# A change to a kernel

A Trainium2 kernel in raw Bass. Each change is traced through the code before it is run; then its result is given, and at the end why.

## The inputs

From the reference program:

~~~python
D_MODEL = 1024
BATCH = 1
SEQ = 256
DEPTH = 2
HEAD_DIM = 64
GRID_W = 64
Q_BLOCK = 128
EPS = 1e-6
NEG_BIG = -1e30
F_MIN = 1e-6
A_HEADS = 6
A_KV_HEADS = 2
ROPE_THETA = 10000.0
B_HEADS = 4
B_KEY_DIM = 64
B_CHUNK = 64
C_HEADS = 6
C_KV_HEADS = 2
C_BRANCHES = ((128, 1), (512, 4), (2048, 16))
D_FF = 2816
CONV_W = 3
A_W = A_HEADS * HEAD_DIM
B_W = B_HEADS * HEAD_DIM
B_K = B_HEADS * B_KEY_DIM
C_W = C_HEADS * HEAD_DIM
MIX_W = A_W + B_W + C_W
SPLITS = (A_W, A_KV_HEADS * HEAD_DIM, A_KV_HEADS * HEAD_DIM,
          B_K, B_K, B_K, B_W, B_W,
          C_W, C_KV_HEADS * HEAD_DIM, C_KV_HEADS * HEAD_DIM)
IN_W = sum(SPLITS)
CONV_CH = 512
CONV_K = 3
FOX_HEADS = 8
FOX_WIDTH = FOX_HEADS * HEAD_DIM
EVEN_IN = 3 * CONV_CH + 3 * FOX_WIDTH + FOX_HEADS
NSA_GROUPS = 4
NSA_HPG = 4
NSA_HEADS = NSA_GROUPS * NSA_HPG
NSA_WIDTH = NSA_HEADS * HEAD_DIM
NSA_KV = NSA_GROUPS * HEAD_DIM
CMP_LEN = 32
CMP_STRIDE = 16
SLC_LEN = 64
SLC_TOPN = 16
WINDOW = 512
SLC_QCHUNK = 16
def setup_inputs(seed=0):
    out = dict(first_inputs(seed))
    for name, value in second_inputs(seed + 1).items():
        if name != "x":
            out[name + "_2"] = value
    return out
def setup_inputs(seed=0):
    import zlib
    import numpy as np
    out = dict(_drawn_inputs(seed))
    spreads = {}
    factors = {'norm_g': 4.089,
     'a_q_norm': 8.0,
     'a_k_norm': 8.0,
     'b_out_norm': 8.0,
     'c_q_norm': 8.0,
     'c_k_norm': 8.0,
     'conv_b': 5.767,
     'ada_b_2': 5.015,
     'norm_g_2': 2.739,
     'even_q_g_2': 56.248,
     'even_k_g_2': 56.525,
     'odd_b_gate_2': 64.0,
     'odd_q_g_2': 47.817,
     'odd_k_g_2': 43.206,
     'odd_cmp_pos_2': 50.295,
     'rel_table_2': 26.28,
     'even_b_f_2': 30.912,
     'odd_cmp_w1_2': 3.312,
     'odd_cmp_w2_2': 2.738,
     'peer_w_q_2': 3.102,
     'peer_keys_2': 3.149,
     'peer_u_2': 3.807,
     'peer_v_2': 3.122}
    for name, (base, spread) in spreads.items():
        noise = np.random.default_rng([zlib.crc32(name.encode()), seed]).standard_normal(out[name].shape)
        drawn = base * np.exp(spread * noise) if base else spread * noise
        out[name] = jnp.asarray(drawn.astype(out[name].dtype))
    for name, factor in factors.items():
        out[name] = (out[name] * factor).astype(out[name].dtype)
    return out
~~~

## The kernel

This version passes the check below. Parts that the changes do not touch are left out, as marked.

~~~python
import math
from contextlib import ExitStack
import numpy as np
import concourse.bass as bass
from concourse import mybir
F32 = mybir.dt.float32
BF16 = mybir.dt.bfloat16
U32 = mybir.dt.uint32
ALU = mybir.AluOpType
ACT = mybir.ActivationFunctionType
AX = mybir.AxisListType
P = 128
D = 1024
T = 256
HD = 64
DC = D // P
TT = T // P
# ... lines 18 to 22 left out
FC = FF // P
GRID_W = 64
SCALE = HD ** -0.5
UNIT = 1024
RING = 8
ADA_RING = 4
ADA = 6 * DC
N_CMP, CMP_LEN, CMP_STRIDE = 15, 32, 16
NSA_H, REL_BUCKETS, REL_MAX = 16, 32, 128
PH, NK, TOPK = 8, 128, 16
U_IN, U_OUT, U_UP, U_DOWN = 22, DC, 2 * FC, FC
# ... lines 34 to 38 left out
B_PEER = (B_FOX + U_FOX + U_PQ, B_FOX + U_FOX + U_PQ + 2 * NK + U_NSA + U_PQ)
B_NSA = B_PEER[0] + 2 * NK
# ... lines 41 to 46 stand in the diff
SET_ROWS = [PH * TOPK * n // P for _, n in SETS]
NR = sum(SET_ROWS)
ROWS = 5
GATES = ND // 4
GPG = GATES // (NG // 2)
def columns():
    at, n = {}, 0
# ... lines 54 to 61 left out
    for name, k in (("png", 4 * DC), ("fcw", 12), ("fq", 1), ("fk_lo", 1), ("fk_hi", 1), ("bf", 1),
                    ("nq", 1), ("nkc_lo", 1), ("nkc_hi", 1), ("nks_lo", 1), ("nks_hi", 1), ("nkw_lo", 1), ("nkw_hi", 1),
                    ("bgate", 48), ("pos", 2 * CMP_LEN)):
        at[name] = n
        n += k
    return at, n
COL, N_COL = columns()
# ... lines 69 to 75 stand in the diff
N_ALIBI, N_LM, N_CAUSAL = 6 * 384, 7 * P, 384
def constants():
    out = np.zeros((P, N_CONST), np.float32)
    put = lambda name, v: out[:, CONST[name][0]:CONST[name][1]].__setitem__(slice(None), v)
# ... lines 80 to 83 left out
    rot = np.zeros((P, P))
# ... lines 85 to 92 left out
    row, col = (t // GRID_W).astype(np.float32), (t % GRID_W).astype(np.float32)
# ... lines 94 to 107 left out
        sel[h, h, :] = -1.0
    put("sel8", sel.reshape(P, -1))
# ... lines 110 to 115 stand in the diff
    p = np.arange(P)
    x = np.arange(384)
# ... lines 118 to 139 left out
    A = np.asarray
# ... lines 141 to 151 left out
        def put(name, v):
            v = v if v.ndim == 2 else v[:, None]
            par[:v.shape[0], COL[name, l]:COL[name, l] + v.shape[1]] = v
# ... lines 155 to 165 left out
    def put(name, v):
        v = v if v.ndim == 2 else v[:, None]
        par[:v.shape[0], COL[name]:COL[name] + v.shape[1]] = v
# ... lines 169 to 176 left out
    pos = g["odd_cmp_pos_2"][0]
# ... lines 178 to 219 left out
    kv = w[:, 1024:1024 + 6 * 256]
# ... lines 221 to 254 left out
def build(nc, io, out):
    ctx = ExitStack()
    with ctx:
        sb = lambda name, shape, dt=F32: ctx.enter_context(nc.sbuf_tensor(name, shape, dt))
        sems = {}
        def sem(name):
            if name not in sems:
                sems[name] = ctx.enter_context(nc.semaphore(name))
            return sems[name]
        ring = sb("ring", [P, RING, DC, P])
        xT = sb("xT", [P, DC, T])
        hT = sb("hT", [P, DC, T])
# ... lines 267 to 279 left out
        extra = sb("extra", [P, 2 * UNIT])
        arena = sb("arena", [P, 128 * T])
        top = [0]
        def place(*shape):
            n = int(np.prod(shape))
            v = arena[:, top[0]:top[0] + n]
            top[0] += n
            assert top[0] <= 128 * T, top[0]
            if len(shape) == 1:
                return v
            names = "abcde"[:len(shape)]
            return v.rearrange(f"p ({' '.join(names)}) -> p {' '.join(names)}", **dict(zip(names[1:], shape[1:])))
        const = lambda name: consts[:, CONST[name][0]:CONST[name][1]]
        ident, ones, blk, rot = const("ident"), const("ones"), const("blk"), const("rot")
        cos, sin, iota, half, lvl = const("cos"), const("sin"), const("iota"), const("half"), const("lvl")
        sel8 = const("sel8").rearrange("p (h m) -> p h m", h=8)
        cmask = const("cmask").rearrange("p (t n) -> p t n", t=TT)
        def col(name, l=None, k=0, n=1):
            at = COL[name if l is None else (name, l)] + k
            return params[:, at:at + n]
# ... lines 300 to 312 left out
        after_levels, top[0] = top[0], levels
# ... lines 314 to 318 left out
        top[0] = after_levels
# ... lines 320 to 333 left out
        top[0] = mixers
# ... lines 335 to 337 left out
        top[0] = levels
        ada_first = [place(D) for _ in range(6)]
        top[0] = mixers
# ... lines 341 to 343 left out
        top[0] = mixers
# ... lines 345 to 347 left out
        kzF = place(4, 2, T)
        vF = place(4, TT, 2, P)
# ... lines 350 to 356 stand in the diff
        Vc = place(2, 4, P)
        top[0] = 0
# ... lines 359 to 367 left out
        gates = place(TT, 48)
# ... lines 369 to 371 left out
        acts = arena[:, 0:NK * ND].rearrange("p (j t) -> p j t", t=ND)
        acts_g = arena[:, 0:NK * ND].rearrange("p (g k t) -> p g k t", k=RING, t=ND)
        rows = arena[:, NK * ND:NK * ND + ROWS * 2 * D].rearrange("p (b x) -> p b x", b=ROWS)
        tail = NK * ND + ROWS * 2 * D
# ... lines 376 to 394 stand in the diff
        chT = sb("chT", [P, 5, ND])
        keysb = sb("keysb", [P, 2 * NK])
# ... lines 397 to 403 stand in the diff
        row_gate = keysb[:, NR:2 * NR]
        dist = [b[:, 0:2 * P].bitcast(BF16).rearrange("p (t x) -> p t x", t=4) for b in (std, rstd)]
        HALF = NK // 2
        PARTS = 3
# ... lines 408 to 413 stand in the diff
        four = ctx.enter_context(nc.psum_tensor("banks", [P, 2048], F32))
        banks = [four[:, 512 * i:512 * (i + 1)] for i in range(4)]
        gate_banks = [[lev[k][:, :] for k in range(2)], [four[:, 1024 * k:1024 * (k + 1)] for k in range(2)]]
        S = lambda u: lev[0][:, 512 * (u % 2):512 * (u % 2) + 512].rearrange("p (h k) -> p h k", h=2)
# ... lines 418 to 420 left out
        def plan(name, n, first=0):
# ... lines 422 to 452 left out
        beside = {3: [("kc", 1, 0), ("vc", 2, 0)], 4: [("statK", 1, 0)], 6: [("statN", 4, 0)], 8: [("statN", 2, 4)],
                  10: [("cs", 2, 0)], 9: [("ct", 1, 0)]}
# ... lines 455 to 468 left out
        freed = lambda *j: (sem(f"freed{job[j] % 4}"), job[j] // 4 + 1)
# ... lines 470 to 487 left out
        def nsa_units():
            us = []
            for c in range(8):
                g2, j = c // 4, c % 4
                for t in range(TT):
                    for br in range(2):
                        at = (8 * g2 + j) * 3 + 1 + br
                        us.append(Unit(rawQ[:, c, t * P:(t + 1) * P], kzN[:, br, g2], vN[:, br, g2],
# ... lines 496 to 498 left out
                                       first=br == 0, last=br == 1))
# ... lines 500 to 508 left out
            return sem("exp_ready"), 2 * (u + 1)
        ADA_TURNS = [[24] + [2] * FC + [6] * 4, [0] + [2] * FC + [6] * 4]
# ... lines 511 to 518 stand in the diff
        row_set = lambda k: 0 if k < SET_ROWS[0] else 1
        ex = ctx.enter_context(nc.Block())
        def counter(eng, chain):
            n = {}
            def seq(ins, signal=chain, value=None):
                if value is None:
                    n[signal] = n.get(signal, 0) + 1
                    ins.then_inc(sem(signal), 1)
                    eng.wait_ge(sem(signal), n[signal])
                else:
                    ins.then_inc(signal, 1)
                    eng.wait_ge(signal, value)
            return seq
        @ex.sync
        def _(sp):
# ... lines 534 to 603 left out
        def _(pe):
            state = {"unit": -1, "pending": False}
            def mm(o, lhsT, rhs, start=True, stop=True, signal=None, **kw):
                ins = nc.tensor.matmul(o, lhsT, rhs, start=start, stop=stop, **kw)
                if signal is not None:
                    ins.then_inc(signal, 1)
                elif state["pending"]:
                    ins.then_inc(sem("units_used"), 1)
                    state["pending"] = False
# ... lines 613 to 712 left out
            for l in range(DEPTH):
# ... lines 714 to 767 left out
                for k in range(4):
                    b = open_job("down", l, k)
                    for j in range(2):
                        for c in range(FC):
                            at = (2 * k + j) * FC + c
# ... lines 773 to 794 left out
                    scores(k)
            def experts(p):
# ... lines 797 to 809 stand in the diff
                    pe.wait_ge(sem("hot_cols"), g * (2 * GPG) + (q + 1))
                    pe.wait_ge(sem("gates_used"), g * (2 * GPG) + (q + 1))
                    for t in range(4):
                        for i in range(PARTS):
                            ins = nc.tensor.matmul(gate_banks[half][k % 2][:, t * 256:t * 256 + HALF], hot_r[:, k % 2, t],
# ... lines 815 to 825 stand in the diff
                            if k % 2 == 0:
                                pe.wait_ge(sem("act_freed"), g * (4 * n) + ((p * NG + g0) * 4 + k // 2 + 1))
                            for c in range(DC):
                                ins = nc.tensor.matmul(banks[k // 2 % 4][:, (k % 2) * ND:(k % 2 + 1) * ND],
                                                       ring[:, u % RING, c], hT[:, c, NS:T], start=c == 0, stop=c == DC - 1)
                                if c == 0:
# ... lines 832 to 853 stand in the diff
                for b in range(4):
                    nc.tensor.matmul(lev[b // 2][:, (b % 2) * 512:(b % 2 + 1) * 512], zero[:, :], consts[:, 0:512],
                                     start=True, stop=True)
                base2 = B_PEER[p] + NK
                def outputs(g0, g1, gates):
                    n = 2 if gates else 1
                    a = acts[:, g0 * RING:g1 * RING].rearrange("p (g k) t -> p g k t", k=n * RING)
                    with pe.Fori(0, (g1 - g0) // n) as g:
                        for k in range(n * RING):
# ... lines 863 to 866 left out
                            for c in range(DC):
                                ins = nc.tensor.matmul(lev[c // 4][:, (c % 4) * T + NS:(c % 4 + 1) * T], ring[:, u % RING, c],
                                                       a[:, bass.ds(g, 1), k], start=False, stop=True,
                                                       skip_group_check=True)
                                if c == 0:
                                    ins.then_inc(sem("units_used"), 1)
# ... lines 873 to 875 left out
                def add_rows(i):
                    t0, n = SETS[i]
                    pe.wait_ge(sem("rows_used"), p * NR + sum(SET_ROWS[:i + 1]))
                    for c in range(DC):
                        ins = nc.tensor.matmul(lev[c // 4][:, (c % 4) * T + t0:(c % 4) * T + t0 + n], ysum[i][:, c * P:(c + 1) * P],
# ... lines 881 to 887 left out
            def mm_(o, lhsT, rhs, signal=None):
                ins = nc.tensor.matmul(o, lhsT, rhs, start=True, stop=True)
                if signal is not None:
                    ins.then_inc(signal, 1)
# ... lines 892 to 920 left out
            def compress():
                pe.wait_ge(sem("pos_ready"), 1)
                for kv in range(2):
                    bm = open_job("cmp", kv)
                    pe.wait_ge(*freed("nin", kv))
                    for l in range(CMP_LEN):
# ... lines 927 to 934 stand in the diff
                pe.wait_ge(sem("hid_ready"), 1)
                b = open_job("kc", 0)
                mm(b[:, 0:2 * N_CMP], w2bd[:, 0], hid[:, 0], signal=filled("kc", 0)[0])
# ... lines 938 to 974 left out
                    tile_nat(b, 1, filled("nin", k)[0])
                elif k == 10:
                    tile_nat(b, 0, filled("nin", k)[0])
                else:
                    tile_T(b, 0, hT, None, first=k == 0, h0=48)
                    tile_T(b, 1, hT, filled("nin", k)[0])
# ... lines 981 to 1005 left out
        def _(act):
            seq = counter(act, "act_chain")
            A = nc.scalar.activation
            def wait(*sv):
                act.wait_ge(*sv)
            def norm(o):
                A(tiny[:, :], epsc[:, :], ACT.Sqrt).then_inc(sem("act_free"), 1)
# ... lines 1013 to 1044 left out
            def attention(name, us, u0, beside={}):
# ... lines 1046 to 1055 left out
                for step in range(n + 3):
# ... lines 1057 to 1072 left out
                    if 0 <= step - 3 < n:
# ... lines 1074 to 1078 left out
                        A(pt[:, u % 2, :, 0:nc_], PTb(u)[:, :, 0:nc_], ACT.Copy).then_inc(sem("pt_ready"), 1)
            def experts(p):
                def scores(k):
                    wait(*filled("ps", p, k))
                    A(sP[:, k // 4, 2 * (k % 4):2 * (k % 4) + 2], bank_of("ps", p, k)[:, :]
                      .rearrange("p (h s k) -> p h s k", h=2, s=2), ACT.Copy).then_inc(freed("ps", p, k)[0], 1)
# ... lines 1085 to 1089 left out
                        scores(k - 1)
                for k in range(3, 8):
# ... lines 1092 to 1115 stand in the diff
                        a = row_act[:, k:k + 1]
                        wait(sem("dotted"), n + 1)
                        A(a, a, ACT.Gelu_apprx_tanh).then_inc(sem("row_gelu"), 1)
                        wait(sem("row_gelu"), n + 1)
                        A(a, a, ACT.Copy, scale=row_gate[:, k:k + 1]).then_inc(sem("weighted"), 1)
                def hot_rows_of(step):
                    n = 2 * p * GATES + step
                    q = step % GATES
                    if n >= 2:
                        wait(sem("gates_filled"), n - 1)
                    for t in range(4):
                        A(dist[q % 2][:, t], iota, ACT.Abs, bias=chT[:, 0, 4 * q + t:4 * q + t + 1])\
# ... lines 1128 to 1156 stand in the diff
                    if step < GATES:
                        g, k = step // GPG, step % GPG
                        for j in range(k * 4 // GPG, (k + 1) * 4 // GPG):
                            gelu_of(NG // 2 + g, j)
# ... lines 1161 to 1167 left out
            A(lbt[:, 2:4], lbt[:, 2:4], ACT.Exp).then_inc(sem("lb_exp"), 1)
# ... lines 1169 to 1254 left out
            def pair(b):
                return b[:, :].rearrange("p (a t) -> p a t", a=2)
# ... lines 1257 to 1259 left out
                    A(v[:, :, hh, hh * HD:(hh + 1) * HD], src, ACT.Copy).then_inc(signal if hh and signal else sem("act_free"), 1)
# ... lines 1261 to 1294 left out
            for t in range(TT):
                last = bias[:, :, P * (TT - 1 - t) + CMP_LEN - 1:T:CMP_STRIDE]
                A(cbias[:, t, :, 0:last.shape[-1]], last, ACT.Copy).then_inc(sem("cbias_ready"), 1)
            for k in NSA_ORDER:
                if k == "w1":
                    for kv in range(2):
                        wait(*filled("cmp", kv))
# ... lines 1302 to 1305 left out
                        if kv == 0:
                            act.sem_inc(sem("hid_ready"), 1)
                    for c in range(2):
                        A(hidrep[:, c, :, 0:N_CMP], hid[:, 1, c].unsqueeze(1).broadcast_to([P, 8, N_CMP]), ACT.Copy)\
                            .then_inc(sem("hidrep_ready") if c else sem("act_free"), 1)
                    continue
                b = bank_of("nin", k)
                if k == 10:
                    wait(sem("g_pre"), 1)
                    A(gates, gates, ACT.Exp).then_inc(sem("g_exp"), 1)
                    for t in range(TT):
                        wait(sem("cs_diff"), t + 1)
                        A(pcs[:, t, :, 0:N_CMP], pcs[:, t, :, 0:N_CMP], ACT.Exp).then_inc(sem("cs_exp"), 1)
# ... lines 1319 to 1325 stand in the diff
                    A(rawK[:, k - 6], pair(b), ACT.Copy).then_inc(freed("nin", k)[0], 1)
                else:
                    values(vN[:, k - 8, 0], b, 0, None)
                    values(vN[:, k - 8, 1], b, 1, freed("nin", k)[0])
                if k == 3:
                    wait(*filled("kc", 0))
                    kb = bank_of("kc", 0)[:, 0:2 * N_CMP].rearrange("p (c n) -> p c n", c=2)
                    A(kcn, kb, ACT.Copy).then_inc(sem("kcn_ready"), 1)
                    seq(A(kcsq, kb, ACT.Square), *freed("kc", 0))
                    act.sem_inc(sem("kcsq_ready"), 1)
                    for c in range(2):
                        wait(*filled("vc", c))
                        A(vrep[:, c], bank_of("vc", c)[:, 0:P], ACT.Copy).then_inc(freed("vc", c)[0], 1)
                elif k == 4:
                    wait(*filled("statK", 0))
                    A(kcrs, bank_of("statK", 0)[:, 0:2 * N_CMP].rearrange("p (c n) -> p c n", c=2), ACT.Sqrt, bias=epsc[:, :],
                      scale=1.0 / HD).then_inc(freed("statK", 0)[0], 1)
                elif k == 5:
                    wait(*freed("nin", 5))
# ... lines 1345 to 1365 left out
        def _(pool):
# ... lines 1367 to 1380 left out
            for l in range(DEPTH):
                attention(("att", l), units_of(l), l * NATT)
                for k in range(FC):
                    g = l * FC + k
                    pool.wait_ge(sem("a_silu"), g + 1)
# ... lines 1386 to 1394 stand in the diff
                        pool.wait_ge(sem("units_used"), B_PEER[p] + NK + NK // 2 + (k - PACED) * (NK // 2 - 4) // (NR - PACED))
                    G.indirect_dma_start(out=rows[:, n % ROWS], out_offset=None, in_=io["peer_rows"],
                                         in_offset=bass.IndirectOffsetOnAxis(ap=eid[:, k:k + 1], axis=0))\
# ... lines 1398 to 1402 left out
        def _(dve):
            V = nc.vector
            seq = counter(dve, "dve_chain")
            def wait(*sv):
                dve.wait_ge(*sv)
# ... lines 1408 to 1559 left out
                        seq(V.tensor_tensor(r2, bank_of("rot", l, i)[:, :].rearrange("p (a t) -> p a t", a=2), bc(sin), ALU.mult),
                            freed("rot", l, i)[0], freed("rot", l, i)[1])
# ... lines 1562 to 1631 left out
            def k_norms(dst, raw, rs, lo, hi):
                for hh, g in enumerate((lo, hi)):
                    last = V.scalar_tensor_tensor(out=dst[:, :, hh], in0=raw, scalar=g, in1=rs, op0=ALU.mult, op1=ALU.mult)
# ... lines 1635 to 1704 stand in the diff
                    k = done[1]
                    n = p * NR + k
# ... lines 1707 to 1710 left out
                    V.scalar_tensor_tensor(out=y, in0=rows[:, n % ROWS, D:2 * D], scalar=row_act[:, k:k + 1], in1=y,
                                           op0=ALU.mult, op1=ALU.add).then_inc(sem("rows_used"), 1)
                    done[1] += 1
                def row():
                    k = done[0]
# ... lines 1716 to 1722 stand in the diff
                                           accum_out=row_act[:, k:k + 1]).then_inc(sem("dotted"), 1)
                    done[0] += 1
# ... lines 1725 to 1736 stand in the diff
                seq(V.tensor_copy(chT[:, 2], part_b))
                seq(V.tensor_copy(part_b, chT[:, 3]))
                seq(V.tensor_copy(chT[:, 4], part_b))
                seq(V.tensor_tensor(chT[:, 3], chT[:, 3], chT[:, 4], ALU.subtract))
                if p == 0:
                    dve.sem_inc(sem("gates_used"), 2)
                def columns_of(step):
# ... lines 1744 to 1747 left out
                    for t in range(4):
                        at = 4 * q + t
                        ins = V.scalar_tensor_tensor(
# ... lines 1751 to 1753 left out
                    ins.then_inc(sem("hot_cols"), 1)
# ... lines 1755 to 1762 left out
                for step in range(2 * GATES):
                    if step % GATES == 0:
                        wait(sem("act_freed"), 4 + p * 4 * NG + (step // GATES + 1) * 2 * NG)
# ... lines 1766 to 1780 left out
            norm(4)
            seq(V.memset(fzero, 0.0))
# ... lines 1783 to 1791 stand in the diff
            pair = lambda b: b[:, :].rearrange("p (a t) -> p a t", a=2)
            wait(*filled("fin", 12))
            R8 = slice(0, 8)
# ... lines 1795 to 1820 left out
            dve.sem_inc(sem("vF_ready"), 1)
# ... lines 1822 to 1826 left out
            seq(V.memset(kvc[:, :, 2], 0.0))
            seq(V.memset(cbias, NEG))
            seq(V.memset(pcs, 0.0))
# ... lines 1830 to 1836 stand in the diff
                for i in range(8):
                    hh = i % 2
                    seq(V.tensor_scalar(Vc[:, c, i // 2, hh * HD:(hh + 1) * HD], vrep[:, c, hh * HD:(hh + 1) * HD],
                                        const("vmask")[:, i:i + 1], None, ALU.mult))
            dve.sem_inc(sem("Vc_ready"), 1)
# ... lines 1842 to 1845 left out
            dve.sem_inc(sem("kzc_ready"), 1)
# ... lines 1847 to 1853 left out
            wait(*filled("nin", 10))
            for t in range(TT):
                seq(V.tensor_tensor(gates[:, t], bank_of("nin", 10)[:, t * P:t * P + 48], col("bgate", None, 0, 48), ALU.add),
                    *(freed("nin", 10) if t else ()))
# ... lines 1858 to 1899 left out
~~~

## The check

Each version is built for the chip and then run in the instruction-level simulator with its race detector on. The run must end, and the outputs must be finite and agree with the reference within bounds. A version can fail by a data race, a semaphore race, a deadlock, NaN or inf, wrong values, a read of memory that it has not written, or a refusal by the build. The simulator fills memory that was never written with NaN and refuses most reads of bytes that still belong to an earlier tile.

## Change 1, to the kernel above

~~~diff
--- before.py
+++ after.py
@@ -41,6 +41,8 @@
 FOX_ORDER = (6, 7, 8, 9, 12, 0, 1, 2, 3, 4, 5, 10, 11)
 NSA_ORDER = (0, 1, 2, "w1", 3, 4, 5, 6, 7, 8, 10, 9)
 NG = NK // RING
+PAIRS = 64
+HB = PH // 2
 SETS = ((0, 64), (64, 32))
 NS = sum(n for _, n in SETS)
 ND = T - NS
@@ -69,7 +71,7 @@
 CONST = {}
 _n = 0
 for _name, _k in (("ident", P), ("ones", P), ("blk", P), ("iota", P), ("half", 2), ("lvl", 8),
-                  ("cmask", 2 * N_CMP), ("vmask", 8), ("rot", P), ("cos", T), ("sin", T), ("sel8", 8 * P)):
+                  ("cmask", 2 * N_CMP), ("vmask", 8), ("first", TOPK), ("rot", P), ("cos", T), ("sin", T), ("sel8", 8 * P)):
     CONST[_name] = (_n, _n + _k)
     _n += _k
 N_CONST = _n
@@ -110,6 +112,7 @@
     tq = p[:, None, None] + P * np.arange(TT)[None, :, None]
     ends = (np.arange(N_CMP) * CMP_STRIDE + CMP_LEN - 1)[None, None, :]
     put("cmask", (ends <= tq).reshape(P, -1))
+    put("first", np.array([0, 16, 24, 32, 40, 44, 48, 52] + list(range(56, 64)))[None])
     put("vmask", (p[:, None] // 16 == np.arange(8)[None]) & (p[:, None] % 16 < N_CMP))
     return out
 def mixer_constants():
@@ -350,7 +353,7 @@
         cum, lsig, fzero = place(T), place(T), place(T)
         top[0] = mixers
         rawQ, rsQ = place(8, T), place(8, T)
-        kvc = place(2, 3, T)
+        kvc = place(2, 3, CMP_STRIDE, T // CMP_STRIDE)
         rawK = place(2, 2, T)
         kzN = place(2, 2, 2, T)
         vN = place(2, 2, TT, 2, P)
@@ -376,19 +379,20 @@
         top[0] = tail
         xn_rest, ysum_rest = place(D), place(D)
         top[0] = tail
-        hit = place(PH * TOPK, TOPK)
+        top[0] = tail + D
+        hits = place(D).bitcast(BF16).rearrange("p (s x r h) -> p s x r h", s=2, x=TOPK, r=TOPK)
         top[0] = NK // 2 * ND
         qP = place(PH, T)
-        cand = qP.rearrange("p h t -> p (h t)").rearrange("p (h a b) -> p h a b", h=PH, a=TOPK)
         sP = place(TT, PH, 2, NK)
-        wk = place(T)
+        wk = place(2, NK)
         sv = place(TT, PH, 2, TOPK)
         siu = place(TT, PH, 2, TOPK).bitcast(U32)
-        sif = place(TT, PH, 2, TOPK)
+        cand = place(HB, PAIRS)
+        pick_b = place(2 * TOPK * HB).bitcast(BF16).rearrange("p (k r h) -> p k r h", k=4, r=TOPK)
+        pick_f = place(2, TOPK, HB)
+        pick_u = place(2, TOPK, HB).bitcast(U32)
         cvv = place(TT, PH, TOPK)
         ciu = place(TT, PH, TOPK).bitcast(U32)
-        cau = place(TT, 2, PH, TOPK).bitcast(U32)
-        caf = place(TT, 2, PH, TOPK)
         chosen = place(TT, 3, PH, TOPK)
         assert top[0] <= NK * ND
         gsum = sb("gsum", [P, TT, PH])
@@ -397,7 +401,7 @@
         w2bd = sb("w2bd", [P, 2, P])
         zero = sb("zero", [P, P])
         folds = sb("folds", [P, NS])
-        copies = sb("copies", [P, len(SETS), P])
+        steps = sb("steps", [P, 2, TOPK, HB], BF16)
         xn = (consts[:, SPENT:SPENT + D], xn_rest)
         ysum = (consts[:, SPENT + D:SPENT + 2 * D], ysum_rest)
         eid = keysb[:, 0:NR].bitcast(U32)
@@ -408,6 +412,8 @@
         extra_b = extra[:, :].bitcast(BF16)
         hot_r = extra_b[:, 0:8 * P].rearrange("p (b t x) -> p b t x", b=2, t=4)
         hot_c = extra_b[:, 8 * P:8 * P + 8 * PARTS * HALF].rearrange("p (b t s x) -> p b t s x", b=2, t=4, s=PARTS)
+        staged = extra[0:NS, 0:D]
+        tokens_in = lambda p, i: (sem(f"xn_in{i}"), 16 * (P // SETS[i][1]) * (p + 1))
         row_act = extra[:, 1280:1280 + NR]
         part_b = extra_b[:, 3072:3072 + ND]
         lev = [ctx.enter_context(nc.psum_tensor(f"lev{i}", [P, 1024], F32)) for i in range(2)]
@@ -511,8 +517,7 @@
         EARLY = 2 * DEPTH * ADA
         ADA_FOX = EARLY - 16 - sum(map(sum, ADA_TURNS))
         FIRST = CONST["ones"][1]
-        EIDS = 3
-        EARLY_DOTS = 12
+        EARLY_DOTS = 16
         LAG = 2
         PACED = EARLY_DOTS + 2 * GATES * 23 // 32 + 3
         dots_at = lambda step: EARLY_DOTS + step * 23 // 32
@@ -797,13 +802,9 @@
                 base = B_PEER[p]
                 for k in range(4):
                     pe.wait_ge(*freed("ps", p, 4 + k))
-                def tokens(i, to):
-                    t0, n = SETS[i]
-                    for at in range(0, P, n):
-                        for c in range(DC):
-                            mm_(to(c)[at:at + n], hT[:, c, t0:t0 + n], ident,
-                                sem("xn_filled") if at + n == P and c == DC - 1 else None)
-                tokens(0, lambda c: lev[0][:, c * P:(c + 1) * P])
+                for c in range(DC):
+                    ins = nc.tensor.transpose(lev[0][0:NS, c * P:(c + 1) * P], hT[:, c, 0:NS], ident)
+                ins.then_inc(sem("xn_filled"), 1)
                 def gates_of(half, g, k):
                     q = (2 * p + half) * GATES + k
                     pe.wait_ge(sem("hot_rows"), g * (2 * GPG) + (q + 1))
@@ -815,11 +816,13 @@
                                                    hot_c[:, k % 2, t, i], start=i == 0, stop=i == PARTS - 1)
                     ins.then_inc(sem("gates_filled"), 1)
                 gate_at = {k * RING // GPG: k for k in range(2 * GPG)}
-                def inputs(g0, g1, gates):
+                def inputs(g0, g1, gates, beside={}):
                     n = 2 if gates else 1
                     with pe.Fori(0, (g1 - g0) // n) as g:
                         for k in range(n * RING):
                             u = base + g0 * RING + k
+                            if k in beside:
+                                beside[k]()
                             if gates and k in gate_at:
                                 gates_of(0, g, gate_at[k])
                             pe.wait_ge(sem(f"unit_in{u % RING}"), g * (16 * n) + 16 * (u // RING + 1))
@@ -832,22 +835,30 @@
                                     ins.then_inc(sem("units_used"), 1)
                                 if c == DC - 1 and k % 2:
                                     ins.then_inc(sem("act_filled"), 1)
-                inputs(0, EIDS, False)
-                pe.wait_ge(sem("chosen"), p * TT + 1)
-                for i in range(2):
-                    mm_(lev[1][:, 512 * i:512 * i + 3 * P], copies[:, i], chosen[:, 0].rearrange("p o h r -> p (o h r)"),
-                        sem("rows_chosen") if i else None)
-                inputs(EIDS, NG // 2, False)
-                pe.wait_ge(sem("xn_ready"), 4 * p + 2)
-                pe.wait_ge(sem("eid_ready"), p + 1)
-                for t in range(TT):
-                    pe.wait_ge(sem("chosen"), p * TT + t + 1)
-                    for o in range(3):
-                        mm_(lev[t][:, o * P:(o + 1) * P], chosen[:, t, o].rearrange("p h r -> p (h r)"), ident,
-                            sem("chosen_filled") if o == 2 else None)
-                tokens(1, lambda c: lev[c // 4][:, 512 + (c % 4) * P:512 + (c % 4 + 1) * P])
+                def rows_of(b):
+                    pe.wait_ge(sem("chosen"), p * 4 + b + 1)
+                    if b:
+                        pe.wait_ge(sem("eid_ready"), p * 4 + 2)
+                    for i, (t0, n) in enumerate(SETS):
+                        w = HB * TOPK * n // P
+                        for g in range(P // n):
+                            h0 = HB * b + g * w // TOPK
+                            mm_(lev[1][g * n:(g + 1) * n, 512 * i + P * b:512 * i + P * b + 3 * w].rearrange("p (o k) -> p o k", o=3),
+                                ident[:, t0:t0 + n], chosen[:, 0, :, h0:h0 + w // TOPK].rearrange("p o h r -> p o (h r)"),
+                                sem("rows_chosen") if i and (g + 1) * n == P else None)
+                def turn_choices():
+                    pe.wait_ge(sem("xn_staged"), 2 * (p + 1))
+                    pe.wait_ge(sem("eid_ready"), 4 * (p + 1))
+                    for t in range(TT):
+                        pe.wait_ge(sem("chosen"), p * 4 + 2 * (t + 1))
+                        for o in range(3):
+                            ins = nc.tensor.transpose(lev[t][:, o * P:(o + 1) * P], chosen[:, t, o].rearrange("p h r -> p (h r)"), ident)
+                        ins.then_inc(sem("chosen_filled"), 1)
+                inputs(0, 1, False, {4: lambda: rows_of(0)})
+                inputs(1, 2, False, {7: lambda: rows_of(1)})
+                inputs(2, NG // 2 - 1, False)
+                inputs(NG // 2 - 1, NG // 2, False, {2: turn_choices})
                 pe.wait_ge(sem("chosen_T"), (p + 1) * TT)
-                pe.wait_ge(sem("xn_ready"), 4 * (p + 1))
                 inputs(NG // 2, NG, True)
                 pe.wait_ge(sem("gates_used"), (2 * p + 1) * GATES + 2)
                 pe.wait_ge(sem("act_freed"), (p + 1) * 4 * NG + 4)
@@ -927,8 +938,9 @@
                         if l % 8 == 0:
                             w = next_unit()
                         last = l == CMP_LEN - 1
-                        mm(bm[:, 0:3 * N_CMP], w[:, l % 8],
-                           kvc[:, kv, :, l:l + CMP_STRIDE * (N_CMP - 1) + 1:CMP_STRIDE], l == 0, last,
+                        at = l // CMP_STRIDE
+                        x = kvc[:, kv, :, l % CMP_STRIDE, at:at + N_CMP]
+                        mm(bm[:, 0:9 * N_CMP], w[:, l % 8], x.unsqueeze(1).broadcast_to([P, 3, 3, N_CMP]), l == 0, last,
                            filled("cmp", kv)[0] if last else None)
             def compressed():
                 pe.wait_ge(sem("w2_in"), 16)
@@ -1092,24 +1104,21 @@
                     scores(k)
                 if p == 0:
                     act.sem_inc(sem("act_freed"), 4)
-                def tokens(i, src):
-                    wait(sem("xn_filled"), 2 * p + i + 1)
-                    for k in range(2):
-                        A(xn[i][:, 512 * k:512 * (k + 1)], src(k), ACT.Copy).then_inc(sem("xn_ready"), 1)
-                tokens(0, lambda k: lev[0][:, 512 * k:512 * (k + 1)])
-                def gelu(g0, g1):
-                    with act.Fori(g0, g1) as g:
-                        for k in range(4):
-                            act.wait_ge(sem("act_filled"), g * 4 + (p * 4 * NG + k + 1))
-                            A(acts_g[:, bass.ds(g, 1), 2 * k:2 * k + 2], banks[k][:, 0:2 * ND]
-                              .rearrange("p (o a t) -> p o a t", o=1, a=2), ACT.Gelu_apprx_tanh).then_inc(sem("act_freed"), 1)
+                wait(sem("xn_filled"), p + 1)
+                for k in range(2):
+                    A(staged[:, 512 * k:512 * (k + 1)], lev[0][0:NS, 512 * k:512 * (k + 1)], ACT.Copy).then_inc(sem("xn_staged"), 1)
+                wait(sem("xn_staged"), 2 * (p + 1))
+                for i, (t0, n) in enumerate(SETS):
+                    for at in range(0, P, n):
+                        act.dma_start(xn[i][at:at + n], staged[t0:t0 + n]).then_inc(sem(f"xn_in{i}"), 16)
                 def gelu_of(g, k):
                     act.wait_ge(sem("act_filled"), (p * NG + g) * 4 + k + 1)
                     A(acts_g[:, g, 2 * k:2 * k + 2], banks[k][:, 0:2 * ND].rearrange("p (a t) -> p a t", a=2),
                       ACT.Gelu_apprx_tanh).then_inc(sem("act_freed"), 1)
-                def exp_of(t):
-                    wait(sem("gate_diff"), p * TT + t + 1)
-                    A(chosen[:, t, 2], chosen[:, t, 2], ACT.Exp).then_inc(sem("gate_exp"), 1)
+                def exp_of(t, b):
+                    wait(sem("gate_diff"), p * 4 + 2 * t + b + 1)
+                    g = chosen[:, t, 2, HB * b:HB * (b + 1)]
+                    A(g, g, ACT.Exp).then_inc(sem("gate_exp"), 1)
                 def weights(k0, k1):
                     for k in range(k0, k1):
                         n = p * NR + k
@@ -1128,29 +1137,28 @@
                             .then_inc(sem("row_dist" if t == 3 else "act_free"), 1)
                     wait(sem("row_dist"), n + 1)
                     A(hot_r[:, q % 2], dist[q % 2], ACT.Relu, bias=ones[:, 0:1], scale=-1.0).then_inc(sem("hot_rows"), 1)
-                gelu(0, 2)
-                exp_of(0)
-                gelu(2, 4)
+                def choices():
+                    for t in range(TT):
+                        wait(sem("chosen_filled"), p * TT + t + 1)
+                        of, at = (slice(NS, P), slice(0, P - NS)) if t == 0 else (slice(0, P), slice(P - NS, ND))
+                        src = lev[t][:, 0:3 * P].rearrange("p (o q) -> p o q", o=3)
+                        A(chT[:, 0, at], src[:, 0, of], ACT.Copy, scale=-1.0).then_inc(sem("act_free"), 1)
+                        A(chT[:, 1:3, at], src[:, 1:3, of], ACT.Copy).then_inc(sem("chosen_T"), 1)
+                    wait(sem("chosen_T"), (p + 1) * TT)
+                    wait(*tokens_in(p, 1))
+                    hot_rows_of(0)
+                    hot_rows_of(1)
+                exp_of(0, 0)
                 done = 0
-                for g in range(4, NG // 2):
-                    for j in range(4):
-                        gelu_of(g, j)
-                        n = 4 * (g - 4) + j
-                        if n == 9:
-                            exp_of(1)
-                        to = n + 1 if n < 4 else 4 + (n - 3) // 2
-                        weights(done, to)
-                        done = to
-                for t in range(TT):
-                    wait(sem("chosen_filled"), p * TT + t + 1)
-                    of, at = (slice(NS, P), slice(0, P - NS)) if t == 0 else (slice(0, P), slice(P - NS, ND))
-                    src = lev[t][:, 0:3 * P].rearrange("p (o q) -> p o q", o=3)
-                    A(chT[:, 0, at], src[:, 0, of], ACT.Copy, scale=-1.0).then_inc(sem("act_free"), 1)
-                    A(chT[:, 1:3, at], src[:, 1:3, of], ACT.Copy).then_inc(sem("chosen_T"), 1)
-                tokens(1, lambda k: lev[k][:, 512:1024])
-                wait(sem("chosen_T"), (p + 1) * TT)
-                hot_rows_of(0)
-                hot_rows_of(1)
+                for n in range(2 * NG):
+                    gelu_of(n // 4, n % 4)
+                    if n in (3, 13, 23):
+                        exp_of((n + 7) // 20, (n + 7) // 10 % 2)
+                    to = min(EARLY_DOTS, max(0, math.floor((4.36 * (n + 1) - 33) / 5.5) + 1))
+                    weights(done, to)
+                    done = to
+                    if n == 28:
+                        choices()
                 for step in range(2 * GATES):
                     if step + 2 < 2 * GATES:
                         hot_rows_of(step + 2)
@@ -1319,7 +1327,8 @@
                     continue
                 wait(*filled("nin", k))
                 if k < 2:
-                    A(kvc[:, k, 0:2], pair(b), ACT.Copy).then_inc(freed("nin", k)[0], 1)
+                    A(kvc[:, k, 0], b[:, 0:T].rearrange("p (n s) -> p s n", s=CMP_STRIDE), ACT.Copy).then_inc(sem("act_free"), 1)
+                    A(kvc[:, k, 1], b[:, T:2 * T].rearrange("p (n s) -> p s n", s=CMP_STRIDE), ACT.Copy).then_inc(freed("nin", k)[0], 1)
                 elif k < 6:
                     A(rawQ[:, 2 * k - 4:2 * k - 2], pair(b), ACT.Copy).then_inc(freed("nin", k)[0], 1)
                 elif k < 8:
@@ -1386,9 +1395,10 @@
                     G.tensor_tensor(zT[:, k], sa[:, g % 2], cv[:, g % 4, 1], ALU.mult).then_inc(sem("z_ready"), 1)
             attention(("attF",), fox_units(), F0)
             def fetch_rows(p):
-                pool.wait_ge(sem("eid_ready"), p + 1)
                 for k in range(NR):
                     n = p * NR + k
+                    if k in (0, SET_ROWS[0] // 2, SET_ROWS[0]):
+                        pool.wait_ge(sem("eid_ready"), 4 * p + (1 if k == 0 else 3 if k < SET_ROWS[0] else 4))
                     if n >= ROWS:
                         pool.wait_ge(sem("rows_used"), n - ROWS + 1)
                     if k >= PACED:
@@ -1635,70 +1645,93 @@
                     if hh == 0:
                         seq(last)
                 return last
-            def choose(p, t, row=None):
-                for h in range(PH):
+            picks = [0]
+            def pick(ins, behind=1):
+                ins.then_inc(sem("pick_chain"), 1)
+                picks[0] += 1
+                if picks[0] > behind:
+                    dve.wait_ge(sem("pick_chain"), picks[0] - behind)
+            def top16(v, i, x, w):
+                for k in range(2):
+                    pick(V.max(v[k][:, 0:8], x[k]))
+                for k in range(2):
+                    pick(V.max_index(i[k][:, 0:8], v[k][:, 0:8], x[k]))
+                for k in range(2):
+                    pick(V.match_replace(w[k], v[k][:, 0:8], x[k], -3e38))
+                for k in range(2):
+                    pick(V.max(v[k][:, 8:16], w[k]))
+                for k in range(2):
+                    pick(V.max_index(i[k][:, 8:16], v[k][:, 8:16], w[k]))
+            def choose(p, t, b, beside, row=None):
+                h0 = HB * b
+                hs = slice(h0, h0 + HB)
+                for h in range(h0, h0 + HB):
                     if h % 2 == 0:
                         wait(*freed("ps", p, 4 * t + h // 2))
-                    if row and h == 3:
-                        expert_rows(p)
-                    if row and h >= 6:
-                        row()
-                    for s in range(2):
-                        x, v, i = sP[:, t, h, s], sv[:, t, h, s], siu[:, t, h, s]
-                        seq(V.max(v[:, 0:8], x))
-                        seq(V.max_index(i[:, 0:8], v[:, 0:8], x))
-                        seq(V.match_replace(wk[:, 0:NK], v[:, 0:8], x, -3e38))
-                        seq(V.max(v[:, 8:16], wk[:, 0:NK]))
-                        seq(V.max_index(i[:, 8:16], v[:, 8:16], wk[:, 0:NK]))
-                flat = lambda a: a.rearrange("p h s r -> p (h s r)")
-                seq(V.tensor_copy(flat(sif[:, t]), flat(siu[:, t])))
-                if t == 0:
-                    wait(*freed("ps", p, 7))
-                seq(V.tensor_tensor(cand, sv[:, t, :, 0].unsqueeze(3).broadcast_to([P, PH, TOPK, TOPK]),
-                                    sv[:, t, :, 1].unsqueeze(2).broadcast_to([P, PH, TOPK, TOPK]), ALU.add))
-                for h in range(PH):
-                    if row and h % 2 == 0:
-                        row()
-                    x, v, i = cand[:, h].rearrange("p a b -> p (a b)"), cvv[:, t, h], ciu[:, t, h]
-                    seq(V.max(v[:, 0:8], x))
-                    seq(V.max_index(i[:, 0:8], v[:, 0:8], x))
-                    seq(V.match_replace(wk, v[:, 0:8], x, -3e38))
-                    seq(V.max(v[:, 8:16], wk))
-                    seq(V.max_index(i[:, 8:16], v[:, 8:16], wk))
-                g = chosen[:, t, 2]
-                seq(V.tensor_tensor(g, cvv[:, t], cvv[:, t, :, 0:1].broadcast_to([P, PH, TOPK]), ALU.subtract), "gate_diff")
-                seq(V.tensor_scalar(cau[:, t, 0], ciu[:, t], 4, None, ALU.logical_shift_right))
-                seq(V.tensor_scalar(cau[:, t, 1], ciu[:, t], 15, None, ALU.bitwise_and))
-                seq(V.tensor_copy(caf[:, t], cau[:, t]))
-                for s in range(2):
+                    top16([sv[:, t, h, s] for s in range(2)], [siu[:, t, h, s] for s in range(2)],
+                          [sP[:, t, h, s] for s in range(2)], [wk[:, s] for s in range(2)])
+                    if h == h0 + 1:
+                        beside()
                     if row:
                         row()
-                    at = caf[:, t, s].rearrange("p h r -> p (h r)").unsqueeze(2).broadcast_to([P, PH * TOPK, TOPK])
-                    io16 = iota[:, 0:TOPK].unsqueeze(1).broadcast_to([P, PH * TOPK, TOPK])
-                    seq(V.tensor_tensor(hit, io16, at, ALU.is_equal))
-                    h4 = hit.rearrange("p (h r) a -> p h r a", h=PH)
+                pick(V.tensor_copy(pick_b[:, 0], siu[:, t, hs, 1].rearrange("p h x -> p x h")), 0)
+                first, second = sv[:, t, hs, 0], sv[:, t, hs, 1]
+                for at, a0, na, nb in ((0, 0, 1, 16), (16, 1, 3, 8), (40, 4, 4, 4), (56, 8, 8, 1)):
+                    pick(V.tensor_tensor(cand[:, :, at:at + na * nb].rearrange("p h (a b) -> p h a b", b=nb),
+                                         first[:, :, a0:a0 + na].unsqueeze(3).broadcast_to([P, HB, na, nb]),
+                                         second[:, :, 0:nb].unsqueeze(2).broadcast_to([P, HB, na, nb]), ALU.add),
+                         0 if at == 56 else 1)
+                for h in range(h0, h0 + HB, 2):
+                    top16([cvv[:, t, h + k] for k in range(2)], [ciu[:, t, h + k] for k in range(2)],
+                          [cand[:, h - h0 + k] for k in range(2)], [wk[:, k, 0:PAIRS] for k in range(2)])
                     if row:
                         row()
-                    seq(V.tensor_tensor(h4, h4, sif[:, t, :, s].unsqueeze(2).broadcast_to([P, PH, TOPK, TOPK]), ALU.mult))
-                    seq(V.tensor_reduce(chosen[:, t, s].rearrange("p h r -> p (h r)"), hit, AX.X, ALU.add))
-                wait(sem("gate_exp"), p * TT + t + 1)
-                seq(V.tensor_reduce(gsum[:, t], g, AX.X, ALU.add))
-                seq(V.reciprocal(gsum[:, t], gsum[:, t]))
-                seq(V.tensor_tensor(g, g, gsum[:, t].unsqueeze(2).broadcast_to([P, PH, TOPK]), ALU.mult), "chosen")
-            def expert_rows(p):
-                wait(sem("rows_chosen"), p + 1)
+                pick(V.tensor_copy(pick_b[:, 1, 0:1], siu[:, t, hs, 0, 0:1].rearrange("p h x -> p x h")), 0)
+                g = chosen[:, t, 2, hs]
+                seq(V.tensor_tensor(g, cvv[:, t, hs], cvv[:, t, hs, 0:1].broadcast_to([P, HB, TOPK]), ALU.subtract), "gate_diff")
+                at = ciu[:, t, hs].rearrange("p h r -> p r h")
+                y, z, m, low = pick_f[:, 0], pick_f[:, 1], pick_u[:, 0], pick_u[:, 1]
+                every = lambda v: v.unsqueeze(1).broadcast_to([P, TOPK, TOPK, HB])
+                each = lambda v: v.unsqueeze(2).broadcast_to([P, TOPK, TOPK, HB])
+                sum_of = lambda k: V.tensor_reduce(chosen[:, t, k, hs].rearrange("p h r -> p r h"),
+                                                   hits[:, k].rearrange("p x r h -> p r h x"), AX.X, ALU.add)
+                pick(V.tensor_copy(pick_b[:, 2], at))
+                pick(V.tensor_tensor(pick_b[:, 1, 1:TOPK], siu[:, t, hs, 0, 1:TOPK].rearrange("p h x -> p x h"),
+                                     siu[:, t, hs, 0, 0:TOPK - 1].rearrange("p h x -> p x h"), ALU.subtract))
+                pick(V.tensor_scalar(y, pick_b[:, 2], 56.0, 0.75, ALU.is_ge, ALU.mult))
+                pick(V.tensor_scalar(z, pick_b[:, 2], 16.0, None, ALU.is_ge))
+                pick(V.scalar_tensor_tensor(out=y, in0=pick_b[:, 2], scalar=40.0, in1=y, op0=ALU.is_ge, op1=ALU.add))
+                pick(V.tensor_tensor(hits[:, 0], every(pick_b[:, 2]), each(steps[:, 0]), ALU.is_ge))
+                pick(V.scalar_tensor_tensor(out=y, in0=y, scalar=0.5, in1=z, op0=ALU.mult, op1=ALU.add))
+                pick(V.tensor_tensor(hits[:, 0], hits[:, 0], each(pick_b[:, 1]), ALU.mult))
+                pick(V.tensor_scalar(m, y, -8.0, 15.0, ALU.mult, ALU.add))
+                pick(sum_of(0))
+                pick(V.tensor_tensor(low, at, m, ALU.bitwise_and), 0)
+                pick(V.tensor_copy(pick_b[:, 3], low), 0)
+                if row:
+                    row()
+                pick(V.tensor_tensor(hits[:, 1], every(pick_b[:, 3]), each(steps[:, 1]), ALU.is_equal))
+                wait(sem("gate_exp"), p * 4 + 2 * t + b + 1)
+                pick(V.tensor_reduce(gsum[:, t, hs], g, AX.X, ALU.add))
+                pick(V.tensor_tensor(hits[:, 1], hits[:, 1], each(pick_b[:, 0]), ALU.mult))
+                pick(V.reciprocal(gsum[:, t, hs], gsum[:, t, hs]))
+                pick(sum_of(1), 0)
+                if row:
+                    row()
+                seq(V.tensor_tensor(g, g, gsum[:, t, hs].unsqueeze(2).broadcast_to([P, HB, TOPK]), ALU.mult), "chosen")
+            def expert_rows(p, b):
+                wait(*freed("ps", p, 7))
+                wait(sem("rows_chosen"), 2 * p + b + 1)
                 first = 0
-                for i, (_, n) in enumerate(SETS):
-                    k = SET_ROWS[i]
-                    for at in range(0, P, n):
-                        R, C = slice(at, at + n), 512 * i + at // n * k
-                        to = slice(first, first + k)
-                        seq(V.tensor_scalar(row_act[R, to], lev[1][R, C:C + k], float(p * NK * NK), None, ALU.add))
-                        seq(V.scalar_tensor_tensor(out=eid[R, to], in0=lev[1][R, P + C:P + C + k], scalar=float(NK),
-                                                   in1=row_act[R, to], op0=ALU.mult, op1=ALU.add))
-                        seq(V.tensor_copy(row_gate[R, to], lev[1][R, 2 * P + C:2 * P + C + k]))
+                for i, k in enumerate(SET_ROWS):
+                    w = k // 2
+                    src = lev[1][:, 512 * i + P * b:512 * i + P * b + 3 * w].rearrange("p (o k) -> p o k", o=3)
+                    to = slice(first + b * w, first + (b + 1) * w)
+                    pick(V.tensor_scalar(row_act[:, to], src[:, 0], float(p * NK * NK), None, ALU.add))
+                    pick(V.tensor_copy(row_gate[:, to], src[:, 2]))
+                    seq(V.scalar_tensor_tensor(out=eid[:, to], in0=src[:, 1], scalar=float(NK), in1=row_act[:, to],
+                                               op0=ALU.mult, op1=ALU.add), "eid_ready")
                     first += k
-                dve.sem_inc(sem("eid_ready"), 1)
             def experts(p):
                 done = [0, 0]
                 def add():
@@ -1716,7 +1749,7 @@
                     n = p * NR + k
                     i = row_set(k)
                     if k == 0 or k == SET_ROWS[0]:
-                        wait(sem("xn_ready"), 4 * p + 2 * i + 2)
+                        wait(*tokens_in(p, i))
                     wait(sem(f"rows_in{n % ROWS}"), 16 * (n // ROWS + 1))
                     u = rows[:, n % ROWS, 0:D]
                     V.tensor_tensor_reduce(out=u, in0=u, in1=xn[i], scale=1.0, scalar=0.0, op0=ALU.mult, op1=ALU.add,
@@ -1725,12 +1758,15 @@
                     if done[0] > LAG:
                         add()
                 seq(V.memset(ysum[0], 0.0))
-                choose(p, 0)
-                choose(p, 1, row)
+                choose(p, 0, 0, lambda: None)
+                choose(p, 0, 1, lambda: expert_rows(p, 0))
+                choose(p, 1, 0, lambda: expert_rows(p, 1), row)
+                choose(p, 1, 1, lambda: None, row)
                 seq(V.memset(ysum[1], 0.0))
                 while done[0] < EARLY_DOTS:
                     row()
                 wait(sem("chosen_T"), (p + 1) * TT)
+                wait(*tokens_in(p, 1))
                 seq(V.tensor_copy(part_b, chT[:, 2]))
                 seq(V.tensor_copy(chT[:, 4], part_b))
                 seq(V.tensor_tensor(chT[:, 3], chT[:, 2], chT[:, 4], ALU.subtract))
@@ -1783,9 +1819,9 @@
             seq(V.memset(cum, 0.0))
             seq(V.memset(zero[:, :], 0.0))
             for i, (t0, n) in enumerate(SETS):
-                seq(V.tensor_copy(copies[:, i].rearrange("p (s n) -> p s n", n=n),
-                                  ident[:, t0:t0 + n].unsqueeze(1).broadcast_to([P, P // n, n])))
                 seq(V.tensor_reduce(folds[:, t0:t0 + n], ident.rearrange("p (s n) -> p n s", n=n), AX.X, ALU.add))
+            for i, at in enumerate((const("first"), iota[:, 0:TOPK])):
+                seq(V.tensor_copy(steps[:, i], at.unsqueeze(2).broadcast_to([P, TOPK, HB])))
             do_ada(ADA_FOX)
             mods(3, 0, 6)
             seq(V.memset(vF, 0.0), "vF_zero")
@@ -1830,7 +1866,8 @@
             seq(V.memset(hidrep, 0.0), "nsa_zero")
             norm(6)
             for kv in range(2):
-                seq(V.tensor_copy(kvc[:, kv, 2, 0:CMP_LEN], col("pos", None, kv * CMP_LEN, CMP_LEN)))
+                seq(V.tensor_copy(kvc[:, kv, 2, :, 0:CMP_LEN // CMP_STRIDE],
+                                  col("pos", None, kv * CMP_LEN, CMP_LEN).rearrange("p (n s) -> p s n", s=CMP_STRIDE)))
             dve.sem_inc(sem("pos_ready"), 1)
             for c in range(2):
                 wait(*freed("vc", c))
~~~

### Trace

1. Hunks in diff order.
- Constants: adds `PAIRS`, `HB` = 4 and const `first` (16 columns), before `rot`.
- `kvc` becomes [2,3,16,16] with the same 1536 floats.
- Arena: `hits` at tail+D; `wk`, `cand`, `pick_b`, `pick_f`, `pick_u` new or resized; `hit`, `sif`, `cau`, `caf` gone.
- `copies` replaced by `steps`; `staged` laid over `extra`; new sems `xn_in0/1`; `EARLY_DOTS` 16.
- PE: transposes into `lev[0]`, `rows_of` into `lev[1]`, `turn_choices`, `beside` hooks.
- Compress: rhs repeated three times, 135 columns.
- ACT: `xn_staged`, six DMAs, unrolled gelus, `exp_of(t, b)`, `choices`.
- ACT: `kvc` copies. Pool: split `eid_ready` waits.
- DVE: `pick` and `top16`, halved `choose` and `expert_rows`, `steps`, `pos`.

2. Space. From 10240: `qP` 2048, `sP` 4096, `wk` 256, `sv` and `siu` 1024, `cand` 256, `pick_b` 128, `pick_f` and `pick_u` 256, `cvv` and `ciu` 512, `chosen` 768. The sum is 9344, ending at 19584, under 20480. `tail` = 20480 + 10240 = 30720; `hits` occupies 31744..32768, the arena end. It aliases `ysum[1]`, which is memset after the last `choose`. It does not touch `xn[1]` at 30720..31744.

3. Compress. `l % 16` picks s and `at` = 0 or 1, so `at:at+15` stays within 16. Element l+16n lies at (s, n+at). The first 45 of the 135 output columns are the old result, and 135 fp32 fit a bank. `pos` is written as [16,2] in the same order. This closes.

4. Does `staged` get overwritten while DMAs read it? It covers `extra` 0..1024, hence `hot_r` and much of `hot_c`. `choices` waits `tokens_in(p, 1)` (64(p+1)), but not set 0. Before it, ACT at n=28 has run `weights` to 16, needing `dotted` 16. DVE waited `tokens_in(p, 0)` before dot 0, so set 0 is covered transitively. DVE waits on set 1 before `part_b` and the columns. Earlier users of `extra` are left out.

5. `rows_of`. Set 0: w=32, g=0,1, heads 4b+2g. Set 1: w=16, g=0..3, heads 4b+g. Outputs are 96 or 48 columns at 512i+128b. Could PE write `lev[1]` for b=1 while DVE reads b=0 from the same bank? `pe.wait_ge(sem("eid_ready"), p * 4 + 2)` follows both b=0 reads. Pool's thresholds 1, 3 and 4 match rows 0, 32 and 64.

6. Can the hooks deadlock? `exp_of` at n=3, 13, 23 gives (0,1), (1,0), (1,1). Each `choose` with rows makes 4+2+1+1 = 8 dots.
- Before `gate_diff` (1,1), 14 dots and 12 adds are done. ACT's `to` at n=22 is floor(67.28/5.5)+1 = 13, so 12 weighted values exist and only 13 dots are required.
- The 15th dot's add needs `weighted` 13: met. The 16th needs 14: n=23 gives floor(71.64/5.5)+1 = 14.
- `turn_choices` sits after units 56 and 57, so `act_filled` is 29 and ACT reaches n=28, where `to` = 16 and then `choices` runs. PE's fill 28 needs 25 gelus, all reachable.
No cycle appears.

7. Selection arithmetic. Pair starts 0, 16, 24, 32, 40, 44, 48, 52, 56..63 cover every (a,b) with (a+1)(b+1) ≤ 16. Mask m: y=0, 1, 1.5, 1.875 gives 15, 7, 3, 0, and each block start ANDs to 0. Differences up to 127 are exact in bf16, and the sum lands in fp32 `chosen`. This closes.

8. DVE ordering under `pick`. With `behind=1`, after op N the queue waits only for `pick_chain` ≥ N−1. So op N+1 may start with N unfinished, and every dependence must be at distance 2 or more. In `top16` the order is max0, max1, idx0, idx1, replace0, replace1, max0, max1, idx0, idx1. Each read is of a result at least two back, so it closes inside.

9. The late part of `choose`: `y` is read two after its write each time, `hits[:, 0]` likewise, and `m` to `low` has `sum_of(0)` between. `low` is issued with 0 before its copy. `gsum` to `reciprocal` has a multiply between. Before `gate_diff`, the filler copy of `siu[..., 0, 0:1]` with behind 0 also drains the last `top16`. All close.

10. The seam after the head loop. The last op of `top16` for h=3 is `pick(V.max_index(i[k][:, 8:16], v[k][:, 8:16], w[k]))` with k=1, writing `siu[:, 0, 3, 1, 8:16]`. Say it is op N; the wait after it is for N−1. In `choose(p, 0, 0, lambda: None)` there is no `row`, and `beside` ran at h=1. The next instruction is `pick(V.tensor_copy(pick_b[:, 0], siu[:, t, hs, 1].rearrange(...)), 0)`. It reads `siu` s=1 for heads 0..3, all 16 entries, including those eight.

11. Does the behind value 0 protect that read? In `pick`, `ins` is already issued when `dve.wait_ge` is emitted, so the 0 orders only what follows the copy. Does engine order protect it? The Trainium skill's VectorE page says the DRAIN does not make a same-engine read-after-write safe without a semaphore; a `tensor_copy` of a just-written tail was measured stale. Nothing printed waits for op N before the copy. The same seam occurs in `choose(p, 0, 1)`. With `row`, a dot and possibly an add stand between, but the first two calls lack even that.

12. Weighing. The `siu` read in step 10 is unordered on every schedule and reached in the first `choose` of p=0. The `staged` overlap, the PSUM bank reuse and the gelu/dot interleave close by their waits. The forecast is a data race on SBUF between the last `max_index` and the following `tensor_copy`.

Verdict before the run: it fails with a data race (chance of passing: 10 in 100).

### Result

The version failed with a data race.

~~~text
RaceCondition: Single-core race (core 0)
READ(arena) without proper synchronization with prior op WRITE(arena) which is DVE instruction #1077, but this READ is only synchronized with DVE instructions through #1076.
Prior Instruction I-15356 : DVE MaxIndex wait:S[pick_chain]>=38 out=[dt.uint32@arena_set+17272:[[32768, 128], [1, 8]]] in=[dt.float32@arena_set+16760:[[32768, 128], [1, 8]], dt.float32@arena_set+16512:[[32768, 128], [1, 128]]]  update:S[pick_chain]++1
Current Instruction I-15358 : DVE TensorCopy wait:S[pick_chain]>=39 out=[dt.bfloat16@arena_set+35840:[[65536, 128], [1, 64]]] in=[dt.uint32@arena_set+17168:[[32768, 128], [1, 16], [32, 4]]]  update:S[pick_chain]++1
~~~

## Trying a fix

Steps 10 and 11 found it: write #1077 is pick 40, the h=3 `max_index` at 17272 = 17168 + 3·32 + 8. The copy from 17168 waits only for `pick_chain` 39. Moving it behind the drained `cand` adds cures every call of `choose`.

~~~diff
--- before.py
+++ after.py
@@ -1675,5 +1675,4 @@
                     if row:
                         row()
-                pick(V.tensor_copy(pick_b[:, 0], siu[:, t, hs, 1].rearrange("p h x -> p x h")), 0)
                 first, second = sv[:, t, hs, 0], sv[:, t, hs, 1]
                 for at, a0, na, nb in ((0, 0, 1, 16), (16, 1, 3, 8), (40, 4, 4, 4), (56, 8, 8, 1)):
@@ -1682,4 +1681,5 @@
                                          second[:, :, 0:nb].unsqueeze(2).broadcast_to([P, HB, na, nb]), ALU.add),
                          0 if at == 56 else 1)
+                pick(V.tensor_copy(pick_b[:, 0], siu[:, t, hs, 1].rearrange("p h x -> p x h")))
                 for h in range(h0, h0 + HB, 2):
                     top16([cvv[:, t, h + k] for k in range(2)], [ciu[:, t, h + k] for k in range(2)],
~~~

The first `cand` add reads only `sv`, whose last write is two picks before the final `max_index`, so the wait for N−1 covers it. The add at 56 drains the chain before the moved copy. The following `top16` touches neither `siu` nor `pick_b`, and its first two maxima read drained `cand`. Pick counts stay the same. The remaining risk is a second fault in the unrun PSUM, DMA or left-out parts, since the run stopped early in the selection. Chance of passing: 77 in 100.

The patched version passed the check.

The pass confirms that the reordered lines give the copy its missing order and that no second fault showed in the check; the patched version was not run on a chip. The patch cures the fault. The drain after the add at 56 already stood there, so no wait is added, and the copy's own full wait is relaxed to the default. The rest of the change stays, and the printed code shows no other place to mend.

## Why change 1 failed

A wait emitted after an instruction orders only what follows it, so the copy's 0 could not protect the copy's own input. Before the change each of these instructions went through `seq`, which waited for that instruction before the next was issued. The message shows that the checker asks for this edge. The Trainium skill's VectorE page agrees: the DRAIN makes no same-engine read-after-write safe. A chip could therefore take stale second-half indices for head 3 and choose wrong experts; not run.

The trace in hindsight. Steps 10 and 11 decided it: they name the exact pair, and note that the 0 orders only what follows the copy. One slip, in step 6: "so 12 weighted values exist" should be 13, since `to` at n=22 is 13; the next bullet of that step already uses 13, and no conclusion depends on it. The arena sum of 9344 ending at 19584, the 135 columns, the `act_filled` count of 29 and the mask values 15, 7, 3, 0 recount correctly. The pass of the patched version settles, for the checker, the doubts about `staged`, reuse of the `lev[1]` bank, the gelu and dot interleave, and the distance-2 ordering inside `top16`. Step 4 left the earlier users of `extra` open, because those lines are left out.

To carry over. When a DVE chain is relaxed to wait for all but the newest instruction, check the first reader after each interleaved group: its input must be at least two picks back, or a full wait must stand before that reader, since a wait emitted after the reader protects only later instructions.
